# A change to a kernel

A Trainium2 kernel in raw Bass. Each change is traced through the code before it is run; then its result is given, and at the end why.

## The inputs

From the reference program:

~~~python
D_MODEL = 1024
BATCH = 1
SEQ = 256
DEPTH = 2
CHUNK = 64
N_A_LAYERS = DEPTH // 2
N_B_LAYERS = DEPTH - N_A_LAYERS
A_HEADS = 8
A_KEY_DIM = 128
A_VAL_DIM = D_MODEL // A_HEADS
A_FORGET_DIM = A_HEADS * A_KEY_DIM
A_IN_DIM = 2 * A_FORGET_DIM + 2 * D_MODEL
B_HEADS = 16
B_HEAD_DIM = D_MODEL // B_HEADS
B_DIM = B_HEADS * B_HEAD_DIM
B_PAST_CHUNKS = 8
B_BAND = (B_PAST_CHUNKS + 1) * CHUNK
REL_CLIP = 256
N_REL = REL_CLIP + CHUNK
FFN_DIM = -(-8 * D_MODEL // (3 * 256)) * 256
NORM_EPS = 1e-6
N_MOD = 6
MASK_VALUE = -1e30
MIN_FORGET = 1e-30
DEPTH_2 = 1
MEM_LEN = 256
EPS = 1e-6
HEAD_DIM = 64
ATTN_WIDTH = D_MODEL // 2
ATTN_Q_HEADS = ATTN_WIDTH // HEAD_DIM
ATTN_KV_HEADS = 2
ATTN_REP = ATTN_Q_HEADS // ATTN_KV_HEADS
KV_WIDTH = ATTN_KV_HEADS * HEAD_DIM
WINDOW = 128
ATTN_BLOCK = 128
SGU_WIDTH = D_MODEL - ATTN_WIDTH
SGU_GROUP_DIM = 64
SGU_GROUPS = SGU_WIDTH // SGU_GROUP_DIM
SGU_CHUNK = 128
IN_WIDTH = ATTN_WIDTH + 2 * KV_WIDTH + 2 * SGU_WIDTH
X_HEADS = 4
def setup_inputs(seed=0):
    out = dict(first_inputs(seed))
    for name, value in second_inputs(seed + 1).items():
        if name != "x":
            out[name + "_2"] = value
    return out
def setup_inputs(seed=0):
    import zlib
    import numpy as np
    out = dict(_drawn_inputs(seed))
    spreads = {}
    factors = {'norm_mix': 2.833,
     'a_out_norm': 3.177,
     'kv_norm': 8.0,
     'q_norm_2': 2.971,
     'attn_sinks_2': 3.686,
     'sgu_norm_2': 5.084,
     'norm_cross_2': 8.0,
     'norm_mem_2': 6.437,
     'cq_norm_2': 8.0,
     'ck_norm_2': 8.0,
     'norm_ffn_2': 8.0}
    for name, (base, spread) in spreads.items():
        noise = np.random.default_rng([zlib.crc32(name.encode()), seed]).standard_normal(out[name].shape)
        drawn = base * np.exp(spread * noise) if base else spread * noise
        out[name] = __import__('jax').numpy.asarray(drawn.astype(out[name].dtype))
    for name, factor in factors.items():
        out[name] = (out[name] * factor).astype(out[name].dtype)
    return out
~~~

## The kernel

This version passes the check below. Parts that the changes do not touch are left out, as marked.

~~~python
from contextlib import ExitStack
import concourse.bass as bass
from concourse import mybir
P = 128
ALU = mybir.AluOpType
ACT = mybir.ActivationFunctionType
F32 = mybir.dt.float32
F32R = mybir.dt.float32r
I32 = mybir.dt.int32
U8 = mybir.dt.uint8
AX = mybir.AxisListType.X
D = 1024
DC = D // P
# ... lines 14 to 23 left out
NGROUP = 4
PER = NE // NGROUP
DE = 512
CAP = 64
EPS = 1e-6
MIN_FORGET = 1e-30
MASKED = -1e30
RING = 6
SLOT = 2048
NBUF = 4
LOOKAHEAD = NBUF - 1
MOD0, MODKV, MOD1 = 0, 48, 64
# ... lines 36 to 42 stand in the diff
                       ("norm_mix_2", 8), ("norm_cross_2", 8), ("norm_mem_2", 8), ("norm_ffn_2", 8),
                       ("a_out_norm", 1), ("out_norm_attn_2", 4), ("out_norm_sgu_2", 4), ("cq_norm_2", 2),
                       ("ck_norm_2", 2)):
        VEC[name] = at
        at += rows
    VEC["q_norm_2"], VEC["k_norm_2"] = at, at + 1
    return at + 2
ROWS2 = table2()
def plan():
    slots, pieces, jobs = [], [], {}
    turn = {"act": 0, "dve": 0}
    outs = []
    def slot(kind, matrix, at):
        slots.append({"kind": kind, "matrix": matrix, "at": at, "n": len(slots)})
        return slots[-1]
    def gemv(name, matrix, n):
        jobs[name] = [slot("gemv", matrix, 256 * i) for i in range(n)]
# ... lines 60 to 68 left out
    def extra(job, engine, n):
        jobs[job] = [bank_of({}, engine, True) for _ in range(n)]
# ... lines 71 to 74 left out
        s.setdefault("pieces", []).append(p["w"])
        pieces.append(p)
        jobs.setdefault(job, []).append(p)
        return p
    def linear(job, matrix, first, n, engine):
        for i in range(n):
            s = slot("lin", matrix, first + 256 * i)
            for half in range(2):
                piece(s, half, job, engine)
    stretch_slots = []
# ... lines 85 to 95 stand in the diff
        for i in range(FFI + 1):
            if i < FFI:
                for part, engine in (("gate", "act"), ("up", "dve")):
                    s = slot("lin", f"ffn_in{layer}", 256 * i + (FFN if part == "up" else 0))
                    for half in range(2):
                        piece(s, half, f"{part}{layer}_{i}", engine)
            if i > 0:
                s = slot("out", f"ffn_out{layer}", 256 * (i - 1))
                for half in range(2):
                    piece(s, half, f"down{layer}_{i - 1}")
            if layer == 1 and i in ROWS_FFN1:
# ... lines 107 to 113 stand in the diff
        return s
    jobs["rows_first"] = [rows_first(k) for k in range(DC)]
    linear("zf", "a_in", D, 1, "act")
    jobs["rows_a"] = []
    for i in range(1, 8):
        job, first = (("zf", D), ("q", -D))[i // 4]
        linear(job, "a_in", first + 256 * i, 1, "act")
        if i > 1:
            jobs["rows_a"].append(rows_slot())
    for r in range(8):
        part, first = ("v", 2 * D) if r < 4 else ("g", 3 * D)
# ... lines 125 to 132 stand in the diff
    jobs["rows_out"].append(rows_slot())
    ffn(0, True)
    jobs["rows_kv"] = []
    for i in range(12):
        job, matrix, first = (("kv_k", "kv", 0), ("kv_v", "kv", 0), ("b_q", "b_q", -2 * D))[i // 4]
        linear(job, matrix, first + 256 * i, 1, "act")
        if i in ROWS_AT:
            jobs["rows_kv"].append(rows_slot())
    linear("b_o", "b_o", 0, 4, "dve")
    ffn(1, False)
# ... lines 143 to 155 left out
def two_blocks(nc, x, c, mod_w, mod_b, norm_mix, norm_ffn, ffn_w_in, ffn_w_out, a_w_in, a_w_out, a_lb,
# ... lines 157 to 161 left out
    slots, pieces, jobs = plan()
    matrices = {"mod0": mod_w[0], "mod1": mod_w[1], "modkv": kv_mod_w, "a_in": a_w_in[0], "a_out": a_w_out[0],
# ... lines 164 to 167 left out
    for s in slots:
        if s["kind"] == "gemv":
            gemv_of[s["n"]] = len(gemv_of)
    with ExitStack() as ctx:
# ... lines 172 to 177 left out
        def part(at, *shape, base=RING * SLOT, rows=P):
            n = 1
            for k in shape:
                n *= k
            assert base + at + n <= ARENA
            flat = arena[0:rows, base + at:base + at + n]
            if len(shape) == 1:
                return flat
            names = "abcd"[:len(shape)]
            return flat.rearrange(f"p ({' '.join(names)}) -> p {' '.join(names)}",
                                  **{k: v for k, v in zip(names, shape)})
# ... lines 189 to 197 left out
        vec1 = sb("vec1", [P, 112])
# ... lines 199 to 201 left out
        mod = sb("mod", [P, 112])
        gain = sb("gain", [P, 5, DC])
        lbs = sb("lbs", [P, 4, HA])
        gsb = sb("gsb", [P, 2, 256])
        cact = sb("cact", [P, DC, 40])
        fold = sb("fold", [P, 8])
# ... lines 208 to 213 left out
            sq = until_experts.enter_context(nc.sbuf_tensor("sq", [P, DC, T], F32))
        y_split = sb("y_split", [P, 2, D], F32R)
# ... lines 216 to 219 left out
        vA = part(12288, TB, D)
# ... lines 221 to 225 left out
        vB = part(4096, TB, D)
# ... lines 227 to 237 left out
        wT = part(5888, 8, P)
        wRow = part(6912, 8, P)
        mix = part(7936, DC, T)
        gain_bc = part(9984, 512)
        sgb = part(10496, 4, P, rows=2)
        two_rows = part(11008, P, rows=2)
        winmask = part(11520, 3, P)
        causal_f = part(11904, P)
        sinks = part(12032, HW)
        kX = part(15872, DC, T)
# ... lines 248 to 254 stand in the diff
        mem_tok, memT = part(15872, TB, D), part(17920, DC, T)
        x_tok = part(0, TB, D)
        c_row = part(2304, P, rows=DC)
        rows1, rows2 = part(2048, P), part(2176, P)
        ps = ctx.enter_context(nc.psum_tensor("ps", [P, 8, 512], F32))
        lin = [ps[:, n, :].rearrange("p (c t) -> p c t", c=2) for n in range(2)]
        acc = ps[:, 2:6, :].rearrange("p b (c t) -> p (b c) t", t=T)
        gps = lambda group: ps[:, 7 - group, 0:256]
        modps = ps[:, 6, 256:368]
        rbc = ps[:, 7, 0:256]
# ... lines 265 to 270 left out
        gemv_mm = sem("gemv_mm")
        folded = sem("folded")
        gemv_sb = sem("gemv_sb")
        gemv_col = sem("gemv_col")
        mod_done = sem("mod_done")
# ... lines 276 to 278 left out
        rows_half = sem("rows_half")
        rows_mm = sem("rows_mm")
        rows_sb = sem("rows_sb")
# ... lines 282 to 299 left out
        def slot_src(s):
            w = matrices[s["matrix"]]
            if s["kind"] == "rows" and s["depth"] == 2:
                return w[P * s["k"]:P * (s["k"] + 2), s["at"]:s["at"] + D].rearrange("(k p) n -> p k n", p=P)
# ... lines 304 to 308 left out
        def slot_dst(s):
            if s["kind"] == "rows" and s["depth"] == 2:
# ... lines 311 to 324 left out
        STATS = {name: i for i, name in enumerate(
# ... lines 326 to 369 left out
        FIRST = {"B": 0, "W": HB, "X": HB + HW}
        COUNT = {"B": HB, "W": HW, "X": HX}
# ... lines 372 to 472 left out
        hn_tok = part(12288, TB, D)
# ... lines 474 to 476 left out
        y_sb = part(15872, D)
# ... lines 478 to 503 left out
        def _(sp):
# ... lines 505 to 511 left out
            for s in slots:
# ... lines 513 to 518 left out
                if n >= RING:
                    old = slots[n - RING]
                    if old["kind"] == "gemv":
                        sp.wait_ge(gemv_mm, gemv_of[old["n"]] + 1)
                    elif old["kind"] == "rows_first":
                        sp.wait_ge(first_mm, old["count"])
                    elif old["kind"] == "rows":
                        sp.wait_ge(rows_done, old["row_count"])
# ... lines 527 to 574 left out
        def _(pool):
# ... lines 576 to 644 left out
        def _(act):
            split = [0]
            def hi_upto(w):
                while split[0] <= min(w, len(pieces) - 1):
                    p = pieces[split[0]]
                    act.wait_ge(slot_in[p["slot"] % RING], slot_use(p["slot"]))
                    if p["w"] >= NBUF:
                        act.wait_ge(piece_done, p["w"] - NBUF + 1)
                    act.activation(piece_buf(p, 0), piece_src(p), ACT.Copy).then_inc(hi_done, 1)
                    split[0] += 1
            def result(pair):
                for p in pair:
# ... lines 657 to 663 stand in the diff
                act.activation(stat[:, 2:4], stps[:, 0:2], ACT.Sqrt, scale=1.0 / D, bias=EPS).then_inc(std_done, 1)
            def squares(name, src, written, job=None):
                for n, chunks in enumerate(CHUNKS):
                    if job and n < 4:
                        hi_upto(jobs[job][2 * n + 1]["w"] + LOOKAHEAD)
                    act.wait_ge(*written(n))
                    if n == 0:
                        for w in SQ_FREE[name]:
                            act.wait_ge(*w)
                    act.activation(sq[:, chunks, :], src[:, chunks, :], ACT.Square).then_inc(sq_done, 1)
# ... lines 674 to 720 left out
            act.activation(gsb[:].rearrange("p a n -> p (a n)"), ps[:, 6, :], ACT.Copy).then_inc(rows_sb, 1)
            hi_upto(1)
            operand_hi("mix0", lambda c_: mod[:, c_:c_ + 1], None)
# ... lines 724 to 729 left out
            for r in range(8):
# ... lines 731 to 737 left out
                if r == 3:
                    act.wait_ge(rows_mm, 1)
                    act.activation(gsb[:].rearrange("p a n -> p (a n)"), ps[:, 6, :], ACT.Copy).then_inc(rows_sb, 1)
                elif r == 7:
# ... lines 742 to 757 left out
            def ffn_act(layer, name, shift, before):
# ... lines 759 to 761 left out
                for i in range(FFI):
                    fi = layer * FFI + i
                    pair = jobs[f"gate{layer}_{i}"]
                    result(pair)
                    if i >= 2:
                        wait_out(act, jobs[f"up{layer}_{i - 2}"][1])
                    act.activation(silu_g[:, i % 2, :, :], bank(pair), ACT.Silu).then_inc(lin_out["act"], 1)
                    for p in jobs[f"up{layer}_{i}"]:
                        hi_upto(p["w"] + LOOKAHEAD)
                    if i > 0:
                        for p in jobs[f"down{layer}_{i - 1}"]:
                            hi_upto(p["w"] + LOOKAHEAD - 1)
                    wait_out(act, jobs[f"up{layer}_{i}"][1])
# ... lines 775 to 782 stand in the diff
                    hi_upto(p["w"] + LOOKAHEAD)
            ffn_act(0, "ffn0", lambda c_: mod[:, 24 + c_:25 + c_], "a_out")
            def attention_act(kind, hi_out, between=lambda i: None):
                first, n = FIRST[kind], COUNT[kind]
                r0, r1, every = runs(kind)
                def exps(i):
                    a = first + i
                    act.wait_ge(at_b, before_b(a + 1))
                    if i >= 2:
                        act.wait_ge(at_t, a - 1)
# ... lines 793 to 798 left out
                def copy(i):
                    a = first + i
# ... lines 801 to 805 left out
                def drain(i):
                    if drains(kind, i) is not None:
                        act.wait_ge(at_o, first + i + 1)
# ... lines 809 to 819 left out
            def kv_act():
                squares("kv", h, lambda n: (acc_done, CHUNKS[n].stop))
                root("kv")
                operand_hi("kv", lambda c_: mod[:, 48 + c_:49 + c_], LAST["up0_10"])
                for n, pair in enumerate(pairs("kv_k")):
                    result(pair)
                    act.activation(kB[:, 2 * n:2 * n + 2, :], bank(pair), ACT.Copy).then_inc(lin_out["act"], 1)
                    if n == 0:
# ... lines 828 to 831 left out
                        act.wait_ge(mem_sq, 2)
                        act.activation(stat[:, 52:54], stat[:, 50:52], ACT.Sqrt, scale=1.0 / D, bias=EPS)\
                           .then_inc(mem_std, 1)
                for n, pair in enumerate(pairs("kv_v")):
                    result(pair)
                    act.activation(vB[:, :, 256 * n:256 * (n + 1)], bank(pair), ACT.Copy).then_inc(lin_out["act"], 1)
            kv_act()
            operand_hi("mix1", lambda c_: mod[:, 64 + c_:65 + c_], LAST["kv_v"])
            def queries(pair):
                n = pairs("b_q").index(pair)
# ... lines 842 to 848 stand in the diff
                if i == 0:
                    hi_upto(jobs["b_q"][7]["w"])
                elif i in (1, 3):
                    queries(pairs("b_q")[(i + 3) // 2])
                elif i == 4:
                    hi_upto(jobs["b_o"][3]["w"])
            def out_hi(i, o):
                if i == 1:
                    act.wait_ge(piece_done, LAST["b_q"] + 1)
                return act.activation(u[:, 0, i // 2, :], o[:, 0:T], ACT.Copy)
# ... lines 859 to 874 left out
            ffn_act(1, "ffn1", lambda c_: mod[:, 88 + c_:89 + c_], "b_o")
# ... lines 876 to 878 left out
            act.activation(stat[:, 14:16], stat[:, 12:14], ACT.Sqrt, scale=1.0 / D, bias=EPS).then_inc(fin, 1)
            operand_hi("mix_2", None, LAST["up1_10"])
            def in2_act():
                for n, pair in enumerate(pairs("in2")):
# ... lines 883 to 896 left out
                    elif n == 2:
# ... lines 898 to 901 left out
                    elif n < 5:
# ... lines 903 to 912 left out
            def between_w(i):
# ... lines 914 to 920 left out
                elif i == 4:
# ... lines 922 to 924 left out
                elif i == 7:
                    act.wait_ge(at_hi, 10)
                    act.activation(sq[:, 0:2, :], mix[:, 0:2, :], ACT.Square).then_inc(w_sq, 1)
                elif i == 8:
                    table_of(ACT.Sqrt)
                elif i == 9:
# ... lines 931 to 944 left out
            act.activation(vX[:, :, 768:D], bank(FILL[14:16]), ACT.Copy).then_inc(lin_out["act"], 1)
# ... lines 946 to 964 left out
            def between_x(i):
                if i == 0:
                    head_queries(3)
                elif i == 1:
# ... lines 969 to 1022 left out
            act.activation(y_split[:, 0, 512:D], y_sb[:, 512:D], ACT.Copy, scale=slot_gate).then_inc(m_yc, 1)
# ... lines 1024 to 1035 left out
        def _(dve):
# ... lines 1037 to 1069 left out
            def operand(name, src, gains, shift, order=range(DC)):
# ... lines 1071 to 1073 left out
                for n in range(DC + 1):
# ... lines 1075 to 1085 left out
                    dve.scalar_tensor_tensor(out=u[:, 1, c_, :], in0=sq[:, c_, :], scalar=s_,
                                             in1=u[:, 0, c_, :].bitcast(F32), op0=ALU.add, op1=ALU.subtract)\
                       .then_inc(u_lo, 1)
            def weighted_rows(s):
                total = rows_sum[s["stretch"]]
                dve.wait_ge(slot_in[s["n"] % RING], slot_use(s["n"]))
                for j in range(s["depth"]):
                    k, rows = s["k"] + j, slot_dst(s)[:, j, :] if s["depth"] == 2 else slot_dst(s)
                    if k == 0:
                        ins = dve.tensor_scalar(total, rows, cact[:, k, 7:8], None, ALU.mult)
                    else:
# ... lines 1097 to 1103 stand in the diff
            def add_gated(job, gate):
                for n, pair in enumerate(pairs(job)):
                    result(pair)
                    for m in range(2):
                        c_ = 2 * n + m
                        ins = dve.scalar_tensor_tensor(out=h[:, c_, :], in0=bank(pair)[:, m, :],
                                                       scalar=gate(c_) if gate else 1.0, in1=h[:, c_, :],
                                                       op0=ALU.mult, op1=ALU.add)
                        if n == 3 and m == 0:
                            ins.then_inc(h_first, 1)
# ... lines 1114 to 1123 left out
            dve.scalar_tensor_tensor(out=xi, in0=si, scalar=1000.0, in1=ti, op0=ALU.mult, op1=ALU.add).then_inc(mask_made, 1)
# ... lines 1125 to 1132 left out
            dve.tensor_reduce(out=fold[:], in_=ident[:].rearrange("p (g j) -> p j g", g=4)[:, 0:8, :], axis=AX,
                              op=ALU.add).then_inc(folded, 1)
# ... lines 1135 to 1139 left out
            dve.tensor_copy(vec1[:], ps[:, 0, 0:112]).then_inc(setup_c, 1)
# ... lines 1141 to 1152 left out
            dve.tensor_scalar(lbs[:, 1, :], lbs[:, 0, :], -1.0, 1.0, ALU.mult, ALU.add).then_inc(setup_c, 1)
            dve.tensor_scalar(lbs[:, 2, :], lbs[:, 0, :], 1.0, -1.0, ALU.mult, ALU.add).then_inc(setup_c, 1)
            dve.wait_ge(gemv_col, 1)
            dve.tensor_tensor(mod[:, 0:16], modps[:, 0:16], vec1[:, 0:16], ALU.add).then_inc(mod_done, 1)
            dve.wait_ge(mod_done, 1)
            dve.scalar_tensor_tensor(out=gain[:, 0, :], in0=mod[:, 8:16], scalar=1.0,
                                     in1=vec2[:, VEC["norm_mix"]:VEC["norm_mix"] + DC],
                                     op0=ALU.add, op1=ALU.mult).then_inc(mod_done, 1)
            dve.wait_ge(mod_done, 2)
            operand("mix0", h, lambda c_: gain[:, 0, c_:c_ + 1], lambda c_: mod[:, c_:c_ + 1])
            for n, p in enumerate(jobs["zf"]):
                lo_upto(p["w"] + LOOKAHEAD)
                wait_out(dve, p)
                dve.tensor_scalar(FP[:, n, :], kd[:, n, :], lbs[:, 1, n:n + 1], lbs[:, 0, n:n + 1],
                                  ALU.mult, ALU.add).then_inc(a_prep, 1)
                dve.tensor_scalar(kA[:, n, :], kd[:, n, :], lbs[:, 2, n:n + 1], lbs[:, 1, n:n + 1],
                                  ALU.mult, ALU.add).then_inc(a_prep, 1)
# ... lines 1170 to 1227 left out
            dve.tensor_scalar(stat[:, 0:16], stps[:, 0:16], 1.0 / P, EPS, ALU.mult, ALU.add).then_inc(a_var, 1)
            dve.wait_ge(a_std, 1)
            dve.reciprocal(stat[:, 32:48], stat[:, 16:32]).then_inc(a_rs, 1)
            dve.wait_ge(a_t, 4)
            for n in range(HA + 1):
                if n < HA:
                    dve.wait_ge(a_bc, 2 * (n // 2) + 2)
                    dve.tensor_tensor(sq[:, n, :], qA[:, n, :], acc[:, n, :], ALU.mult).then_inc(a_g, 1)
                if n >= 1:
                    dve.wait_ge(a_hi, n)
# ... lines 1238 to 1244 stand in the diff
                                     op0=ALU.add, op1=ALU.mult).then_inc(mod_done, 1)
            add_gated("a_out", lambda c_: mod[:, 16 + c_:17 + c_])
            def ffn_dve(layer, name, gains, shift, gate, between=lambda i: None):
                lo_upto(jobs[f"gate{layer}_0"][0]["w"] + LOOKAHEAD - 1)
                norm_rstd(name)
                operand(name, h, gains, shift)
                for i in range(FFI):
                    fi = layer * FFI + i
                    for p in jobs[f"gate{layer}_{i}"]:
                        lo_upto(p["w"] + LOOKAHEAD)
                    pair = jobs[f"up{layer}_{i}"]
                    result(pair)
                    wait_out(dve, jobs[f"gate{layer}_{i}"][0])
# ... lines 1258 to 1261 left out
                    if i > 0:
                        for p in jobs[f"down{layer}_{i - 1}"]:
                            lo_upto(p["w"] + LOOKAHEAD - 1)
                    between(i)
                    if layer == 0:
                        weighted_rows(jobs[f"rows_ffn{i}"][0])
# ... lines 1268 to 1270 left out
                    for s in jobs[f"rows_ffn{i}"][1:] if layer == 0 else ():
                        weighted_rows(s)
                    if layer == 1 and i in ROWS_FFN1:
                        weighted_rows(jobs[f"rows_gate{i}"][0])
                lo_upto(LAST[f"down{layer}_{FFI - 1}"] + LOOKAHEAD - 1)
                for c_ in range(DC):
                    if c_ % 4 < 2:
                        dve.wait_ge(acc_bank, 2 * layer + c_ // 4 + 1)
                    else:
                        dve.wait_ge(piece_done, jobs[f"down{layer}_{FFI - 1}"][c_ // 4]["w"] + 1)
# ... lines 1281 to 1288 stand in the diff
                    dve.scalar_tensor_tensor(out=gain[:, g, :], in0=mod[:, at:at + DC], scalar=1.0, in1=gain_of,
                                             op0=ALU.add, op1=ALU.mult).then_inc(mod_done, 1)
                dve.tensor_tensor(gain[:, 0, :], vec2[:, VEC["final_norm"]:VEC["final_norm"] + DC],
                                  vec2[:, VEC["norm_mix_2"]:VEC["norm_mix_2"] + DC], ALU.mult).then_inc(mod_done, 1)
                final = vec2[:, VEC["final_norm"]:VEC["final_norm"] + DC]
                dve.tensor_copy(weigh[:, :, 0], ones[:, 0:DC]).then_inc(mod_done, 1)
# ... lines 1295 to 1308 stand in the diff
            ffn_dve(0, "ffn0", lambda c_: gain[:, 1, c_:c_ + 1], lambda c_: mod[:, 24 + c_:25 + c_],
                    lambda c_: mod[:, 40 + c_:41 + c_], lambda i: new_gains() if i == FFI - 1 else None)
            def attention_dve(kind, lo_out, between=lambda i: None):
                first, n = FIRST[kind], COUNT[kind]
                r0, r1, every = runs(kind)
                def scores(i):
                    a, at = first + i, before_b(first + i)
                    if i >= 2:
                        dve.wait_ge(at_e, 2 * (a - 1))
                    src, maxima = ps[:, 2 + i % 2, :], small[:, 0, 2 * a:2 * a + 2]
# ... lines 1319 to 1326 left out
                    if kind == "W":
                        for m, (c0, c1) in enumerate(((0, P), (P, 3 * P))):
                            dve.scalar_tensor_tensor(out=sc_sb[:, i % 2, 1 + c0:1 + c1], in0=src[:, c0:c1],
                                                     scalar=q_rstd[:, 2 * i + m:2 * i + m + 1],
                                                     in1=winmask[:, c0 // P:c1 // P, :].rearrange("p b k -> p (b k)"),
                                                     op0=ALU.mult, op1=ALU.add).then_inc(at_b, 1)
# ... lines 1333 to 1340 left out
                def probs(i):
                    a = first + i
# ... lines 1343 to 1368 left out
            operand("kv", h, lambda c_: gain[:, 2, c_:c_ + 1], lambda c_: mod[:, 48 + c_:49 + c_])
# ... lines 1370 to 1391 left out
            for c_ in range(DC):
                dve.wait_ge(u_hi, 8 * OPERANDS["mix1"] + c_ + 1)
                dve.scalar_tensor_tensor(out=u[:, 1, c_, :], in0=sq[:, c_, :], scalar=mod[:, 64 + c_:65 + c_],
                                         in1=u[:, 0, c_, :].bitcast(F32), op0=ALU.add, op1=ALU.subtract)\
# ... lines 1396 to 1402 left out
            def amid_b(i):
                if i == 0:
                    lo_upto(jobs["b_q"][7]["w"])
                elif i in (2, 4, 5):
# ... lines 1407 to 1409 left out
            def key_norm(i):
# ... lines 1411 to 1414 left out
                elif i < 6:
# ... lines 1416 to 1419 left out
            dve.wait_ge(mod_done, 12)
            add_gated("b_o", lambda c_: mod[:, 80 + c_:81 + c_])
            ffn_dve(1, "ffn1", lambda c_: gain[:, 4, c_:c_ + 1], lambda c_: mod[:, 88 + c_:89 + c_],
                    lambda c_: mod[:, 104 + c_:105 + c_], lambda i: last_gate() if i == FFI - 1 else None)
# ... lines 1424 to 1454 left out
            def between_w(i):
# ... lines 1456 to 1466 left out
                elif i == 2:
# ... lines 1468 to 1471 left out
                elif i == 7:
                    wait_out(dve, HALF1)
                    dve.reciprocal(half_std[:, 1, :], half_std[:, 1, :]).then_inc(w_rs, 1)
                elif i == 8:
# ... lines 1476 to 1528 left out
            step(dve.tensor_scalar(number_100, slot_no[:, 0, 0:PER], -101.0, None, ALU.add))
# ... lines 1530 to 1534 left out
            group = og.rearrange("p b (g o) -> p b g o", o=1).to_broadcast([P, TB, NGROUP, PER])
# ... lines 1536 to 1539 left out
            step(dve.tensor_tensor(spread_out(prod), logits[:, :, NGROUP:].rearrange("p b (g e) -> p b g e", g=NGROUP),
                                   group, ALU.mult))
            step(dve.tensor_reduce(out=loc, in_=prod.rearrange("p b (g e) -> p b e g", g=NGROUP), axis=AX,
                                   op=ALU.add))
            first_max(loc, PER, o1, eq8, 4)
            step(dve.scalar_tensor_tensor(out=loc2, in0=o1, scalar=-3e38, in1=loc, op0=ALU.mult, op1=ALU.add))
            first_max(loc2, PER, o2, eq8, 9)
            step(dve.tensor_tensor(loc, o1, o2, ALU.add))
            step(dve.tensor_tensor(spread_out(both), of_group(loc), group, ALU.mult))
# ... lines 1549 to 1551 left out
            step(dve.tensor_tensor(spread_out(M1), of_group(o1), group, ALU.mult))
            step(dve.tensor_tensor(spread_out(M2), of_group(o2), group, ALU.mult))
            assert steps[0] == ROUTED
            dve.wait_ge(m_rank, 1)
            step(dve.scalar_tensor_tensor(out=R, in0=ps[:, 6, 128:192].rearrange("p (b e) -> p b e", b=TB),
                                          scalar=1.0, in1=both, op0=ALU.add, op1=ALU.mult))
            def route_end():
# ... lines 1559 to 1562 left out
                step(dve.tensor_scalar(rs[:, 11, :], rs[:, 8, :], 1.0, None, ALU.add))
# ... lines 1564 to 1568 left out
                step(*[dve.scalar_tensor_tensor(out=G[:, b, :], in0=M1[:, b, :], scalar=rs[:, 12, b:b + 1],
                                                in1=G[:, b, :], op0=ALU.mult, op1=ALU.add) for b in range(TB)])
# ... lines 1571 to 1595 left out
            def gates_pair(first):
                dve.wait_ge(m_t, first)
                gates_e(first, 0)
                gates_e(first + 1, 1)
            def select_pair(first, gathered):
                dve.wait_ge(m_g, gathered)
                select_e(first, 0)
                select_e(first + 1, 1)
# ... lines 1604 to 1631 left out
            dve.tensor_copy(y_sb[64:128, 512:D], ps[64:128, 6, :]).then_inc(y_dve, 1)
# ... lines 1633 to 1656 left out
        def _(pe):
            col = [0]
            def linear(p, by_token=False, order=range(DC)):
# ... lines 1660 to 1664 left out
                for b in blocks:
                    for at, k in enumerate(order):
                        for n, (w_, x_) in enumerate(((hi, 0), (hi, 1), (lo, 0))):
                            first, last = at == 0 and n == 0, at == DC - 1 and n == 2
                            if by_token:
                                mm = pe.matmul(o[:, P * b:P * (b + 1)], u[:, x_, k, P * b:P * (b + 1)],
                                               w_[:, k, :], start=first, stop=last)
                            else:
                                mm = pe.matmul(o, w_[:, k, :], u[:, x_, k, :], start=first, stop=last)
# ... lines 1674 to 1692 left out
            def linear_tokens(pair):
# ... lines 1694 to 1697 left out
                first_buf = p["w"] % NBUF
                for b in range(TB):
                    for k in range(DC):
                        for n, (w_, x_) in enumerate(((0, 0), (0, 1), (1, 0))):
                            mm = pe.matmul(lin[p["out"] % 2][:, b, :].rearrange("p (c n) -> p c n", c=2),
                                           u[:, x_, k, P * b:P * (b + 1)],
                                           wsplit[:, first_buf:first_buf + 2, w_, P * k:P * (k + 1)],
                                           start=(k == 0 and n == 0), stop=(k == DC - 1 and n == 2))
                mm.then_inc(piece_done, 2)
            def column(group):
# ... lines 1708 to 1715 stand in the diff
                    group, j = divmod(gemv_of[s["n"]], 8)
                    pe.wait_ge(slot_in[s["n"] % RING], slot_use(s["n"]))
# ... lines 1718 to 1724 stand in the diff
                for s in some:
                    pe.wait_ge(slot_in[s["n"] % RING], slot_use(s["n"]))
                    for g in range(4):
                        mm = pe.matmul(ps[32 * g:32 * g + 32, 6, :], cact[:, s["k"], 7:39],
                                       slot_dst(s)[:, 512 * g:512 * (g + 1)], start=(s["k"] == (6 if s["at"] else 0)),
                                       stop=(s["k"] == DC - 1 and s["at"] == 0), skip_group_check=True)
# ... lines 1731 to 1737 stand in the diff
                                   skip_group_check=True)
                return mm
            def columns(rows, copied, to, parts=4):
                pe.wait_ge(rows_sb, copied)
                for m in range(parts):
                    mm = pe.matmul(to[:, m:4 * parts:parts], rows[:, P * m:P * (m + 1)], ident[:, 0:P:32], start=True, stop=True)
                return mm
            def sums(name, some=range(4)):
                first = 5 * STATS[name] + 1
                for n in some:
                    for k in (2 * n, 2 * n + 1):
                        pe.wait_ge(sq_done, first + (k - 3 if n == 3 else n))
# ... lines 1750 to 1759 left out
            def warm(pair, n):
                if pair[0]["engine_before"]:
                    pe.wait_ge(lin_out[pair[0]["engine_before"]], pair[0]["turn_before"])
                for _ in range(n):
# ... lines 1764 to 1811 left out
            columns(gsb[:].rearrange("p a n -> p (a n)"), 1, modps[:, 0:16]).then_inc(gemv_col, 1)
# ... lines 1813 to 1827 left out
                        mm = pe.matmul(ps[:, 2 + b, P * n:P * (n + 1)], k_[:, hh, P * tb:P * (tb + 1)],
                                       q_[:, hh, P * tb:P * (tb + 1)], start=True, stop=True)
                    mm.then_inc(a_mm, 1)
            for r in range(8):
                pair = jobs[("v" if r < 4 else "g") + str(r)]
                if r == 4:
                    columns(gsb[:].rearrange("p a n -> p (a n)"), 2, modps[:, 16:32]).then_inc(gemv_col, 1)
                if r < 4:
                    linear_tokens(pair)
                    first_rows(jobs[f"rows_round{r}"] if r < 2 else ())
# ... lines 1838 to 1844 stand in the diff
                round_(r)
            pe.wait_ge(folded, 1)
            column(0).then_inc(gemv_col, 1)
            pe.wait_ge(a_dec, 16)
            wait_out(pe, jobs["g7"][-1])
            for b in range(2):
                for n in range(4):
                    mm = pe.matmul(ps[:, b, P * n:P * (n + 1)], kd[:, 4 * b + n, 0:P], qd[:, 4 * b + n, P:T],
                                   start=True, stop=True)
                mm.then_inc(a_mm, 1)
# ... lines 1855 to 1875 left out
            def ffn_pe(layer, name):
                spread(name)
                warm(jobs[f"gate{layer}_0"], 4)
                for i in range(FFI + 1):
                    if i < FFI:
                        if i == 0:
                            linears(jobs[f"gate{layer}_{i}"], (u_lo, 8 * OPERANDS[name]))
                        for p in jobs[f"up{layer}_{i}"] if i == 0 else jobs[f"gate{layer}_{i}"] + jobs[f"up{layer}_{i}"]:
                            linear(p)
                    if i > 0:
                        fi = layer * FFI + i - 1
                        pe.wait_ge(f_lo, fi + 1)
                        for p in jobs[f"down{layer}_{i - 1}"]:
                            pe.wait_ge(lo_done, p["w"] + 1)
                            for jj in range(4):
                                c_ = 4 * p["half"] + jj
                                for k in range(2):
                                    for n, (lo, x_) in enumerate(((0, 0), (0, 1), (1, 0))):
                                        mm = pe.matmul(acc[:, c_, :], piece_buf(p, lo)[:, k, P * jj:P * (jj + 1)],
                                                       hid[:, fi % 2, x_, k, :],
                                                       start=(i == 1 and c_ % 2 == 0 and k == 0 and n == 0),
                                                       stop=(i == FFI and k == 1 and n == 2),
                                                       skip_group_check=True)
# ... lines 1899 to 1915 stand in the diff
                first, n = FIRST[kind], COUNT[kind]
                def scores(i):
                    a = first + i
                    if i >= 2 and kind == "W":
                        pe.wait_ge(at_b, before_b(a - 1))
                    elif i >= 2:
                        pe.wait_ge(at_e, 2 * (a - 1))
                    arriving(i)
                    o = ps[:, 2 + i % 2, :]
# ... lines 1925 to 1933 left out
                def turn_(i):
                    a = first + i
# ... lines 1936 to 1942 left out
                def outputs(i):
                    a = first + i
# ... lines 1945 to 1983 left out
            for pair in pairs("kv_v"):
                linear_tokens(pair)
            pe.wait_ge(mem_rs, 3)
            pe.wait_ge(b_relt, 2)
            for c_ in range(DC):
                for b in range(TB):
                    mm = pe.matmul(acc[:, c_, P * b:P * (b + 1)], mem_tok[:, b, P * c_:P * (c_ + 1)],
                                   mem_diag[:, b, :], start=True, stop=True)
                if c_ % 4 == 3:
# ... lines 1993 to 2003 stand in the diff
                    if n == 0:
                        linear_pair(FILL[0:2], (u_lo, 8 * OPERANDS["mem"]))
                    elif 2 <= n < 8:
                        linear(FILL[n])
                    elif n >= 8 and n % 2 == 0:
                        linear_tokens(FILL[n:n + 2])
            def out_chunk(c_, n, job="b_o"):
                pair = pairs(job)[n]
                if c_ == 0:
# ... lines 2013 to 2022 left out
            def amid_b(i):
                if i < 3:
                    linear(jobs["b_q"][5 + i])
                elif i >= 5:
# ... lines 2027 to 2047 left out
            pe.wait_ge(mod_done, 12)
# ... lines 2049 to 2059 left out
            for n, p in enumerate(jobs["in2"][:8]):
                if n == 0:
                    linear_pair(jobs["in2"][0:2], (u_lo, 40))
                elif n > 1:
# ... lines 2064 to 2088 left out
            def between_w(i):
# ... lines 2090 to 2106 left out
                elif i == 7:
# ... lines 2108 to 2110 left out
                elif i == 8:
# ... lines 2112 to 2146 left out
            def between_x(i):
# ... lines 2148 to 2152 left out
                elif i == 0:
                    query_sums(3).then_inc(x_ss, 1)
                elif i >= 2:
# ... lines 2156 to 2213 left out
            def up(copied, k, w_, loaded, halves=False):
                own = slice(CAP * k, CAP * (k + 1))
                pe.wait_ge(m_x, copied)
                for m in range(2):
                    pe.wait_ge((w1_in, w3_in)[m][w_], loaded)
                    for c_ in range(DC):
                        if halves and m == 1 and c_ == DC // 2:
                            pe.wait_ge(w3_half, 16)
                        for j in range(2):
                            mm = pe.matmul(ps[64 * j:64 * j + 64, 0, 256 * m:256 * (m + 1)], xe[:, c_, own],
                                           w13[w_][:, m, c_, 256 * j:256 * (j + 1)], start=(c_ == 0),
# ... lines 2225 to 2235 left out
            def down(n, w_, loaded):
                pe.wait_ge(m_tc, n + 1)
                pe.wait_ge(w2_in[w_], loaded)
                for m in range(2):
                    for jk in range(2):
                        for j in range(2):
                            mm = pe.matmul(ps[64 * j:64 * j + 64, 6, :], tt[:, P * m + 64 * jk:P * m + 64 * jk + 64],
                                           w2b[w_][:, 2 * jk + m, 512 * j:512 * (j + 1)],
# ... lines 2244 to 2254 left out
            def middle(i, at, follows=True):
                n, k, w_ = 6 * i + at, at % 2, at % 3
                loaded, pair = 32 * i + 16 * (at // 3 + 1), 3 * i + (at + 1) // 2
                up(n + 2 - k, k, w_, loaded, halves=not follows)
                if k == 1 and follows:
                    gather(pair, 0, 4 * pair + 4, 2 * n)
                elif k == 0:
# ... lines 2262 to 2266 left out
                elif k == 0:
                    scatter(3 * i + at // 2, blocks=(1,))
                down(n, w_, loaded)
# ... lines 2270 to 2283 left out
            for _ in range(8):
# ... lines 2285 to 2311 left out
def kernel(**inputs):
# ... lines 2313 to 2322 left out
    out = nc.dram_tensor("out_0", (1, T, D), F32, kind="ExternalOutput")
# ... lines 2324 to 2326 left out
~~~

## The check

Each version is built for the chip and then run in the instruction-level simulator with its race detector on. The run must end, and the outputs must be finite and agree with the reference within bounds. A version can fail by a data race, a semaphore race, a deadlock, NaN or inf, wrong values, a read of memory that it has not written, or a refusal by the build. The simulator fills memory that was never written with NaN and refuses most reads of bytes that still belong to an earlier tile. The race detector takes semaphore waits and drains, with what follows from them, as order. Queue order serves between TensorE's matmuls and transposes, except in the row-tile case below; on another engine it does not order a compute instruction's write after an earlier compute instruction's read, whatever the distance. It also counts as data races, when nothing orders them, two engines on one PSUM bank and 32-partition quadrant, reads included; two matmuls from different row tiles of one tiling mode into one bank and quadrant; and two Pool instructions in which different Q7 cores both read or both write the same 16 partitions, the cores being counted from each operand's start partition. A wait on an engine's compute instruction covers its earlier compute instructions. Most reads of SBUF or PSUM bytes last written under another tensor's name are refused, padding included.

## Change 1, to the kernel above

~~~diff
--- before.py
+++ after.py
@@ -36,7 +36,8 @@
 VEC = {}
 ROWS_AT = (1, 3, 5, 7)
 ROWS_FFN1 = (1, 3, 5, 7)
-ROWS_DONE = (6, 14, 22, 30, 34, 38)
+HALF_WIDE = (2, 5, 6)
+ROWS_DONE = (6, 14, 18, 26, 34, 38, 42)
 def table2():
     at = 0
     for name, rows in (("norm_mix", 16), ("norm_ffn", 16), ("a_lb", 8), ("kv_norm", 8), ("final_norm", 8),
@@ -85,11 +86,12 @@
     def rows_slot():
         count = len(stretch_slots)
         n = next(i for i, done in enumerate(ROWS_DONE) if count < done)
-        matrix, at, depth = (("mod0", 2 * D), ("modkv", 0), ("mod1", 0), ("mod1", 2 * D), ("mod1", 4 * D),
-                             ("mod1", 5 * D))[n] + (2 if n > 3 else 1,)
+        matrix, at, depth = (("mod0", 2 * D), ("modkv", 0), ("mod0", 5 * D), ("mod1", 0), ("mod1", 2 * D),
+                             ("mod1", 4 * D), ("mod1", 5 * D))[n] + (2 if n in HALF_WIDE else 1,)
         s = slot("rows", matrix, at)
         s["stretch"], s["k"], s["depth"], s["row_count"] = (
             n, depth * (count - (ROWS_DONE[n - 1] if n else 0)), depth, count + 1)
+        s["half_count"] = sum(other["depth"] == 2 for other in stretch_slots) + 1
         stretch_slots.append(s)
         return s
     def ffn(layer, with_gemv):
@@ -107,7 +109,7 @@
                 jobs[f"rows_gate{i}"] = [rows_slot()]
             if with_gemv:
                 if i < FFI:
-                    jobs[f"rows_ffn{i}"] = [rows_slot() for _ in range(2)]
+                    jobs[f"rows_ffn{i}"] = [rows_slot() for _ in range(3 if 3 <= i < 7 else 2)]
     def rows_first(k, at=0):
         s = slot("rows_first", "mod0", at)
         s["k"], s["count"] = k, (k if at == 0 else DC + k - 6) + 1
@@ -125,8 +127,9 @@
         linear(part + str(r), "a_in", first + 256 * (r % 4), 1, "act")
         if r < 2:
             jobs[f"rows_round{r}"] = [rows_first(6 + r, 2 * D)]
-        gemv(f"gemv_round{r}", "mod0", 1)
-        jobs[f"gemv_round{r}"][0]["at"] = 4 * D + 256 * r
+        if r < 4:
+            gemv(f"gemv_round{r}", "mod0", 1)
+            jobs[f"gemv_round{r}"][0]["at"] = 4 * D + 256 * r
     linear("a_out", "a_out", 0, 3, "dve")
     jobs["rows_out"] = [rows_slot()]
     linear("a_out", "a_out", 768, 1, "dve")
@@ -248,7 +251,7 @@
         vX = part(17920, TB, D)
         qX = late[:, RING * SLOT:].rearrange("p (c t) -> p c t", c=DC)
         key_sq = late[:, RING * SLOT:].rearrange("p (c t) -> p c t", c=DC)
-        rows_sum = (part(14336, 2048), part(8192, 2048), part(10240, 2048), part(13312, 2048),
+        rows_sum = (part(14336, 2048), part(8192, 2048), part(4096, D), part(10240, 2048), part(13312, 2048),
                     late[:, RING * SLOT:RING * SLOT + D], part(8192, D))
         late_rows = sq[:, 0:4, :].rearrange("p (s c) t -> p s (c t)", s=2)
         mem_squares, mem_diag = part(0, TB, D), part(12416, TB, P)
@@ -657,7 +660,7 @@
                     hi_upto(p["w"] + LOOKAHEAD)
                 act.wait_ge(piece_done, pair[1]["w"] + 1)
             def gemv_rows(group):
-                act.wait_ge(gemv_mm, 8 * group + 8)
+                act.wait_ge(gemv_mm, 4)
                 act.activation(gsb[:, group, :], gps(group), ACT.Copy).then_inc(gemv_sb, 1)
             def root(name):
                 act.wait_ge(sum_done, STATS[name] + 1)
@@ -775,8 +778,8 @@
                     if fi >= 2:
                         act.wait_ge(piece_done, jobs[f"down{(fi - 2) // FFI}_{(fi - 2) % FFI}"][1]["w"] + 1)
                     act.activation(hid[:, fi % 2, 0, :, :], hidden[:, i % 2, :, :], ACT.Copy).then_inc(f_hi, 1)
-                    if (layer, i) in ((0, 4), (0, 8), (1, 9)):
-                        act.wait_ge(rows_mm, 5 if layer == 1 else 1 + i // 4)
+                    if (layer, i) in ((0, 4), (0, 6), (0, 8), (1, 9)):
+                        act.wait_ge(rows_mm, 6 if layer == 1 else i // 2)
                         act.activation(gsb[:].rearrange("p a n -> p (a n)"), ps[:, 7, :], ACT.Copy)\
                            .then_inc(rows_sb, 1)
                 for p in jobs[f"down{layer}_{FFI - 1}"]:
@@ -842,7 +845,7 @@
                 result(pair)
                 act.activation(qB[:, 2 * n:2 * n + 2, :], bank(pair), ACT.Copy, scale=0.125).then_inc(lin_out["act"], 1)
             queries(pairs("b_q")[0])
-            act.wait_ge(rows_mm, 4)
+            act.wait_ge(rows_mm, 5)
             act.activation(late_rows, ps[:, 4:6, :], ACT.Copy).then_inc(rows_sb, 1)
             queries(pairs("b_q")[1])
             def amid_b(i):
@@ -1097,7 +1100,7 @@
                         if j == 0:
                             dve.wait_ge(rows_done, s["row_count"] - 1)
                         else:
-                            dve.wait_ge(rows_half, s["row_count"] - ROWS_DONE[3])
+                            dve.wait_ge(rows_half, s["half_count"])
                         ins = dve.scalar_tensor_tensor(out=total, in0=rows, scalar=cact[:, k, 7:8], in1=total,
                                                        op0=ALU.mult, op1=ALU.add)
                     ins.then_inc(rows_done if j == s["depth"] - 1 else rows_half, 1)
@@ -1238,7 +1241,7 @@
                     dve.tensor_tensor(u[:, 1, n - 1, :], sq[:, n - 1, :], u[:, 0, n - 1, :].bitcast(F32),
                                       ALU.subtract).then_inc(a_lo, 1)
             dve.wait_ge(gemv_col, 3)
-            dve.tensor_tensor(mod[:, 16:48], modps[:, 16:48], vec1[:, 16:48], ALU.add).then_inc(mod_done, 1)
+            dve.tensor_tensor(mod[:, 16:40], modps[:, 16:40], vec1[:, 16:40], ALU.add).then_inc(mod_done, 1)
             dve.wait_ge(mod_done, 3)
             dve.scalar_tensor_tensor(out=gain[:, 1, :], in0=mod[:, 32:40], scalar=1.0,
                                      in1=vec2[:, VEC["norm_ffn"]:VEC["norm_ffn"] + DC],
@@ -1281,8 +1284,8 @@
                     dve.scalar_tensor_tensor(out=h[:, c_, :], in0=acc[:, c_, :], scalar=gate(c_), in1=h[:, c_, :],
                                              op0=ALU.mult, op1=ALU.add).then_inc(acc_done, 1)
             def new_gains():
-                dve.wait_ge(gemv_col, 5)
-                dve.tensor_tensor(mod[:, 48:80], modps[:, 48:80], vec1[:, 48:80], ALU.add).then_inc(mod_done, 1)
+                dve.wait_ge(gemv_col, 6)
+                dve.tensor_tensor(mod[:, 40:80], modps[:, 40:80], vec1[:, 40:80], ALU.add).then_inc(mod_done, 1)
                 dve.wait_ge(mod_done, 5)
                 for g, at, gain_of in ((2, 56, vec2[:, VEC["kv_norm"]:VEC["kv_norm"] + DC]),
                                        (3, 72, vec2[:, VEC["norm_mix"] + DC:VEC["norm_mix"] + 2 * DC])):
@@ -1295,14 +1298,14 @@
                 dve.tensor_tensor(weigh[:, :, 1], final, final, ALU.mult).then_inc(mod_done, 1)
                 dve.wait_ge(mod_done, 10)
             def last_gains():
-                dve.wait_ge(gemv_col, 6)
+                dve.wait_ge(gemv_col, 7)
                 dve.tensor_tensor(mod[:, 80:104], modps[:, 80:104], vec1[:, 80:104], ALU.add).then_inc(mod_done, 1)
                 dve.wait_ge(mod_done, 11)
                 dve.scalar_tensor_tensor(out=gain[:, 4, :], in0=mod[:, 96:96 + DC], scalar=1.0,
                                          in1=vec2[:, VEC["norm_ffn"] + DC:VEC["norm_ffn"] + 2 * DC],
                                          op0=ALU.add, op1=ALU.mult).then_inc(mod_done, 1)
             def last_gate():
-                dve.wait_ge(gemv_col, 7)
+                dve.wait_ge(gemv_col, 8)
                 dve.tensor_tensor(mod[:, 104:112], modps[:, 104:112], vec1[:, 104:112], ALU.add).then_inc(mod_done, 1)
                 dve.wait_ge(mod_done, 13)
             dve.wait_ge(mod_done, 4)
@@ -1708,8 +1711,8 @@
                 pe.wait_ge(gemv_sb, group + 1)
                 first = 16 * (group + 2)
                 for m in range(2):
-                    mm = pe.matmul(modps[:, first + m:first + 16:2], gsb[:, group, P * m:P * (m + 1)],
-                                   fold[:], start=True, stop=True)
+                    mm = pe.matmul(modps[:, first + m:first + 8:2], gsb[:, group, P * m:P * (m + 1)],
+                                   fold[:, 0:4], start=True, stop=True)
                 return mm
             def gemv(some):
                 for s in some:
@@ -1718,7 +1721,7 @@
                     w_ = slot_dst(s)
                     for k in range(DC):
                         mm = pe.matmul(gps(group)[32 * (k % 4):32 * (k % 4) + 32, :], cact[:, k, 7 - j:39 - j],
-                                       w_[:, k, :], start=(j == 0 and k < 4), stop=(j == 7 and k >= 4),
+                                       w_[:, k, :], start=(j == 0 and k < 4), stop=(j == 3 and k >= 4),
                                        skip_group_check=True)
                     mm.then_inc(gemv_mm, 1)
             def first_rows(some):
@@ -1731,7 +1734,7 @@
                     mm.then_inc(first_mm, 1)
             def row_sums(stretch, bank_):
                 pe.wait_ge(rows_done, ROWS_DONE[stretch])
-                n = 512 if stretch < 4 else 256
+                n = 256 if stretch in HALF_WIDE else 512
                 for g in range(4):
                     mm = pe.matmul(bank_[32 * g:32 * g + 32, 0:n], ones[:, 0:32],
                                    rows_sum[stretch][:, n * g:n * (g + 1)], start=stretch > 0, stop=True,
@@ -1838,7 +1841,6 @@
                     gemv(jobs[f"gemv_round{r}"])
                 else:
                     linear(pair[0])
-                    gemv(jobs[f"gemv_round{r}"])
                     linear(pair[1])
                 if r == 3:
                     row_sums(0, ps[:, 6, :]).then_inc(rows_mm, 1)
@@ -1899,17 +1901,19 @@
                                 if i == FFI and jj == 1:
                                     mm.then_inc(acc_bank, 1)
                             mm.then_inc(piece_done, 1)
-                    if layer == 0 and i in (3, 7):
-                        row_sums(1 + i // 4, ps[:, 7, :]).then_inc(rows_mm, 1)
+                    if layer == 0 and i in (3, 5, 7):
+                        row_sums(i // 2, ps[:, 7, :]).then_inc(rows_mm, 1)
                     elif layer == 0 and i in (4, 8):
                         pe.wait_ge(mod_done, 3)
-                        columns(gsb[:].rearrange("p a n -> p (a n)"), 2 + i // 4,
+                        columns(gsb[:].rearrange("p a n -> p (a n)"), 1 + i // 2,
                                 modps[:, 32 + 4 * i:48 + 4 * i]).then_inc(gemv_col, 1)
+                    elif layer == 0 and i == 6:
+                        columns(gsb[:].rearrange("p a n -> p (a n)"), 4, modps[:, 40:48], 2).then_inc(gemv_col, 1)
                     elif layer == 1 and i == 8:
-                        row_sums(5, ps[:, 7, :]).then_inc(rows_mm, 1)
+                        row_sums(6, ps[:, 7, :]).then_inc(rows_mm, 1)
                     elif layer == 1 and i == 9:
                         pe.wait_ge(mod_done, 12)
-                        columns(gsb[:].rearrange("p a n -> p (a n)"), 6, modps[:, 104:112], 2).then_inc(gemv_col, 1)
+                        columns(gsb[:].rearrange("p a n -> p (a n)"), 7, modps[:, 104:112], 2).then_inc(gemv_col, 1)
             ffn_pe(0, "ffn0")
             def attention_pe(kind, keys, queries, values, chunks, bias=None, between=lambda i: None,
                              arriving=lambda i: None):
@@ -1993,11 +1997,11 @@
                     mm.then_inc(x_tp, 1)
             linear_pair(jobs["b_q"][0:2], (u_lo, 24))
             pe.wait_ge(x_tc, 2)
-            row_sums(3, ps[:, 4, :])
-            row_sums(4, ps[:, 5, :]).then_inc(rows_mm, 1)
+            row_sums(4, ps[:, 4, :])
+            row_sums(5, ps[:, 5, :]).then_inc(rows_mm, 1)
             linear(jobs["b_q"][2])
             columns(late_rows[:, 0, :], 5, modps[:, 80:96])
-            columns(late_rows[:, 1, :], 5, modps[:, 96:104], 2).then_inc(gemv_col, 1)
+            columns(late_rows[:, 1, :], 6, modps[:, 96:104], 2).then_inc(gemv_col, 1)
             linear(jobs["b_q"][3])
             def memory(i):
                 for n in range(filled(i - 1) if i >= 0 else 0, filled(i)):
~~~

### Trace

1. The hunks in order.
- Constants: `ROWS_DONE` has seven stretches, with half-wide ones 2, 5 and 6.
- `rows_slot`: new stretch 2 is `mod0` at 5*D, depth 2. Later stretches shift by one, and `half_count` is new.
- `ffn`: three row slots for i = 3..6.
- Rounds: gemv only for r < 4.
- `rows_sum`: entry `part(4096, D)` is inserted.
- ACT: `gemv_rows` waits for 4. Copies of bank 7 come at (0,4), (0,6), (0,8) and (1,9). The late wait becomes `rows_mm` 5.
- DVE: `rows_half` waits for `half_count`. `mod` is added in ranges 16:40 and 40:80. `gemv_col` waits become 6, 7, 8.
- PE: `column` is narrowed, the gemv stop moves to j == 3, and `row_sums` widths, indices, `columns` counts and modps ranges change.

2. Row slot counts. FFN_DIM is 2816, so there are 11 steps of 256. `rows_a` gives 6 (i = 2..7) and `rows_out` gives 2, total 8. In ffn0 the totals after i = 0..10 are 10, 12, 14, 17, 20, 23, 26, 28, 30, 32, 34. `rows_kv` brings 38 and ffn1 brings 42, which equals the last `ROWS_DONE`. Stretch 2 covers counts 14..17, with k = 0, 2, 4, 6 at depth 2, so all eight row blocks are covered.

3. Can PE wait for rows that DVE cannot reach? After i = 3 PE needs 14, reached at DVE i = 2. After i = 5 it needs 18, reached inside DVE i = 4 (17..20). After i = 7 it needs 26, reached at DVE i = 6. Each is from an earlier DVE step.

4. Can the ring of six starve? For i = 3..6 a step has gate, up, down and three rows, six slots. DVE handles pieces up to gate[i+1] before `weighted_rows` of step i. That gate slot is gate[i] + 6, and gate[i] was split earlier on both engines. The third row slot of step i replaces the third of step i-1, or at i = 3 the second of step 2, both consumed at the end of the previous step. At i = 7, gate8 replaces the last row slot of step 6, consumed at the end of DVE i = 6. No cycle appears.

5. `half_count`. Stretch 2 gives 1..4, stretch 5 gives 5..8, stretch 6 gives 9..12. Each j = 0 instruction adds one to `rows_half`, and j = 1 waits for exactly that number. The accumulation into `total` is ordered.

6. Gemv. There are now four slots, group 0, j = 0..3. `start` is at j == 0 and `stop` at j == 3, and ACT waits for `gemv_mm` 4. `fold[:, 0:4]` picks rows 0..3 of each block of 32. The output `modps[:, 32+m:40:2]` has four columns for m = 0 and 1, which fills 32..39 for offsets 4D + 256j. Columns 40..47 now come from stretch 2. The shapes agree.

7. `rows_mm`. Increments are stretch 0 → 1, stretch 1 → 2, stretch 2 → 3, stretch 3 → 4, stretches 4 and 5 together → 5, stretch 6 → 6. ACT waits i//2 = 2, 3, 4 at i = 4, 6, 8, then 5 late and 6 in layer 1. All match.

8. Bank 7 and `gsb`. `row_sums` after i = 5 writes bank 7 once PE has waited for the `rows_sb` 3 copy in the i = 4 `columns`. The i = 6 `columns` waits for 4 before the i = 7 `row_sums`. ACT overwrites `gsb` at i = 6 only after `rows_mm` 3, a PE instruction later than the i = 4 reads, and at i = 8 after `rows_mm` 4, later than the i = 6 reads. The half-wide sum leaves columns 256..511 of bank 7 from stretch 1, which were written, and only two parts are read.

9. `gemv_col`. Increments are setup 1, r == 4 → 2, `column(0)` → 3, i = 4 → 4, i = 6 → 5, i = 8 → 6, late → 7, layer 1 → 8. DVE waits for 1, 3, 6, 7, 8. `modps[:, 40:48]` with parts = 2 fits four columns for each m, and is written after `mod_done` 3 was waited for at i = 4. DVE adds 40:80 only after 6. These hold.

10. `rows_sum[2]` at 4096..5119 lies under `vB`. `vB` is written by ACT after the `kv_v` pieces, which PE issues after the i = 5 `row_sums`, so `result` covers that read. Other tenants of 4096 are in lines left out, and nothing is claimed for them.

11. `rows_sb`, by count. The setup copy gives 1 and the r == 3 copy gives 2. Layer 0 gives 3 at i = 4, 4 at i = 6 and 5 at i = 8. `act.activation(late_rows, ps[:, 4:6, :], ACT.Copy).then_inc(rows_sb, 1)` gives 6, and layer 1 gives 7. The PE waits are 1, 2, 3, 4, 5 (1 + 8//2), and then `columns(late_rows[:, 0, :], 5, modps[:, 80:96])`. That line stands unchanged in the diff, while the next one was raised to 6. Value 5 belongs to the i = 8 copy in ffn0, so the first call does not wait for the late copy.

12. Does anything else order the late copy before this read? PE runs `row_sums(5, ...)` (raises `rows_mm` to 5), then `linear(jobs["b_q"][2])`, then the read. ACT runs `queries` on pair 0, waits for `rows_mm` 5, copies, then runs `queries` on pair 1. The high split of `b_q[2]` was produced by `hi_upto(w + LOOKAHEAD)` in `result` of pair 0 at the latest, before the copy. The output half of `b_q[2]` goes to the bank last evacuated in the `kv_v` phase, also before the copy. The low split is from DVE, which shows no printed wait on `rows_sb`. The body of `linear` is partly left out, but no printed producer of its operands waits for the copy. The wait for 6 sits in the second `columns`, after the first has already been issued, and orders nothing backward.

13. Consequence. PE reads `late_rows[:, 0, :]`, bytes of `sq`, while ACT writes them, with no semaphore between. In timing, one `linear` of 24 matmuls may be long enough for the copy to finish, so values may still come out right. The detector takes only waits and drains as order across engines, so the pair is reported either way. The bytes were written earlier under `sq`, so an unwritten read is less likely.

14. Weighing. Counts, ring, banks and shapes agree everywhere except the first late `columns`, whose wait of 5 is already met by the i = 8 copy. That gap holds on every schedule. Wrong values are a possible second effect, met only if the copy is late. The forecast is a data race between the ACT write of `late_rows` and the PE read.

Verdict before the run: it fails with a data race (chance of passing: 4 in 100).

### Result

The version failed with a data race.

~~~text
RaceCondition: Single-core race (core 0)
READ(sq) without proper synchronization with prior op WRITE(sq) which is Activation instruction #277, but this READ is only synchronized with Activation instructions through #273.
Prior Instruction I-1297 : ACT Activation wait:S[rows_mm]>=5 out=[dt.float32@sq_set:[[2048, 128], [1, 1024]]] in=[dt.float32@ps_set+2048:[[4096, 128], [1, 1024]], 0, 1, 0] func=ActivationFunctionType.Copy  update:S[rows_sb]++1
Current Instruction I-8300 :  PE Matmult wait:S[rows_sb]>=5 out=[dt.float32@ps_set+3408:[[4096, 128], [4, 4]]] in=[dt.float32@ident_set:[[128, 128], [32, 4]], dt.float32@sq_set:[[2048, 128], [1, 128]]] start_tensor_calc=True stop_tensor_calc=True tile_size=(128, 128) tile_position=(0, 0) 
~~~

## Trying a fix

Steps 11 and 12 found this fault. The READ(sq) in I-8300 is the first late `columns`, waiting for `rows_sb` 5; the WRITE(sq) in I-1297, Activation instruction #277, is the `late_rows` copy that raises it to 6. The first call has to wait for 6.

~~~diff
--- before.py
+++ after.py
@@ -2001,5 +2001,5 @@
             row_sums(5, ps[:, 5, :]).then_inc(rows_mm, 1)
             linear(jobs["b_q"][2])
-            columns(late_rows[:, 0, :], 5, modps[:, 80:96])
+            columns(late_rows[:, 0, :], 6, modps[:, 80:96])
             columns(late_rows[:, 1, :], 6, modps[:, 96:104], 2).then_inc(gemv_col, 1)
             linear(jobs["b_q"][3])
~~~

With 6 the first `columns` waits for the sixth increment of `rows_sb`, which is the late copy itself, so the read of `late_rows` follows the write. The copy needs only `rows_mm` 5, raised before this wait, so no cycle arises. The remaining risk is a second fault that this race hid, such as another tenant of `part(4096, D)` in left-out lines or a count there that the change did not raise. The printed counts agree, so a pass is likely. Chance of passing: 85 in 100.

The patched version passed the check.

The run confirms that waiting for `rows_sb` 6 closes the reported race, and no other fault showed in the check; the patched version was not run on a chip. The patch cures the fault. It keeps all of the change and gives up no valid overlap: the next `columns` already waited for 6, so only the first call's four matmuls are held back. No other printed wait needs mending.

## Why change 1 failed

The deciding rule is the check's: across engines only semaphore waits and drains, with what follows from them, give order. Before the change the late copy was itself the fifth increment of `rows_sb`, so the unchanged 5 protected this read.

The Trainium skill's overview also calls unsynchronized access to the same memory a real hazard. A chip could read stale `sq` into `modps[:, 80:96]`. The `linear` in between may hide that by timing; not run.

The trace in hindsight. Step 11 decided it, and step 12 found nothing else that orders the read. The message settles what step 12 had to take partly from left-out lines, the output half of `b_q[2]` and the body of `linear`. Step 10 left the other tenants at 4096 open; the patched version passes, so the check found no clash there. That pass also supports the counts in steps 2 to 9 under this check. Step 13's remark that the values may still come out right stays open: not run.

To carry over. When a change inserts an increment into a counted semaphore, recount every later wait on it, including unchanged lines beside edited ones; a later wait on the same queue does not protect a read issued before it.
